# A change to a kernel

A Trainium2 kernel in Tile. Each change is traced through the code before it is run; then its result is given, and at the end why.

## The inputs

From the reference program:

~~~python
D_MODEL = 1024
BATCH = 1
SEQ = 2048
DEPTH = 2
HEAD_DIM = 64
ROT_DIM = HEAD_DIM // 4
ROPE_THETA = 500000.0
BLK = 128
DSW_HEADS = 8
DSW_WIDTH = DSW_HEADS * HEAD_DIM
DSW_PATTERNS = ((128, 1), (512, 4), (2048, 16))
DIFF_HEADS = 4
DIFF_QK_WIDTH = DIFF_HEADS * 2 * HEAD_DIM
DIFF_V_DIM = 2 * HEAD_DIM
DIFF_WIDTH = DIFF_HEADS * DIFF_V_DIM
ATT_SPLITS = (DSW_WIDTH, DSW_WIDTH, DSW_WIDTH, DSW_WIDTH,
              DIFF_QK_WIDTH, DIFF_QK_WIDTH, DIFF_WIDTH, DIFF_WIDTH)
ATT_IN = sum(ATT_SPLITS)
ATT_OUT_IN = DSW_WIDTH + DIFF_WIDTH
SGU_WIDTH = 2 * D_MODEL
SGU_GROUPS = 8
SGU_CHUNK = 128
SGU_IN = 3 * SGU_WIDTH
N_EVEN = (DEPTH + 1) // 2
N_ODD = DEPTH // 2
RMS_EPS = 1e-6
LN_EPS = 1e-5
NEG_INF = -1e30
kernel_name = "hybrid_dilated_diff_sgu_trunk"
_drawn_inputs = setup_inputs
def setup_inputs(seed: int = 0) -> dict:
    key = jax.random.key(seed)
    ks = jax.random.split(key, 20)
    nrm = jax.random.normal
    f32 = jnp.float32
    D = D_MODEL
    return {
        "x": nrm(ks[0], (BATCH, SEQ, D), f32),
        "att_norm": 1.0 + 0.02 * nrm(ks[1], (N_EVEN, D), f32),
        "att_w_in": nrm(ks[2], (N_EVEN, D, ATT_IN), f32) * D ** -0.5,
        "dsw_q_norm": 1.0 + 0.02 * nrm(ks[3], (N_EVEN, HEAD_DIM), f32),
        "dsw_k_norm": 1.0 + 0.02 * nrm(ks[4], (N_EVEN, HEAD_DIM), f32),
        "diff_q_norm": 1.0 + 0.02 * nrm(ks[5], (N_EVEN, HEAD_DIM), f32),
        "diff_k_norm": 1.0 + 0.02 * nrm(ks[6], (N_EVEN, HEAD_DIM), f32),
        "diff_lam_q1": 0.1 * nrm(ks[7], (N_EVEN, HEAD_DIM), f32),
        "diff_lam_k1": 0.1 * nrm(ks[8], (N_EVEN, HEAD_DIM), f32),
        "diff_lam_q2": 0.1 * nrm(ks[9], (N_EVEN, HEAD_DIM), f32),
        "diff_lam_k2": 0.1 * nrm(ks[10], (N_EVEN, HEAD_DIM), f32),
        "diff_subln": 1.0 + 0.02 * nrm(ks[11], (N_EVEN, DIFF_V_DIM), f32),
        "att_w_out": nrm(ks[12], (N_EVEN, ATT_OUT_IN, D), f32) * ATT_OUT_IN ** -0.5,
        "sgu_norm": 1.0 + 0.02 * nrm(ks[13], (N_ODD, D), f32),
        "sgu_w_in": nrm(ks[14], (N_ODD, D, SGU_IN), f32) * D ** -0.5,
        "sgu_ln_g": 1.0 + 0.02 * nrm(ks[15], (N_ODD, SGU_WIDTH), f32),
        "sgu_ln_b": 0.02 * nrm(ks[16], (N_ODD, SGU_WIDTH), f32),
        "sgu_w_s": nrm(ks[17], (N_ODD, SGU_GROUPS, SGU_CHUNK, SGU_CHUNK), f32) * SGU_CHUNK ** -0.5,
        "sgu_b_s": 1.0 + 0.1 * nrm(ks[18], (N_ODD, SGU_GROUPS, SGU_CHUNK), f32),
        "sgu_w_out": nrm(ks[19], (N_ODD, SGU_WIDTH, D), f32) * SGU_WIDTH ** -0.5,
    }
def setup_inputs(seed=0):
    import zlib
    import numpy as np
    out = dict(_drawn_inputs(seed))
    spreads = {}
    factors = {'att_norm': 3.384,
     'dsw_q_norm': 8.0,
     'dsw_k_norm': 8.0,
     'diff_q_norm': 7.192,
     'diff_k_norm': 7.098,
     'diff_lam_q1': 179.712,
     'diff_lam_k1': 34.912,
     'diff_lam_q2': 8.0,
     'diff_lam_k2': 8.0,
     'diff_subln': 7.424,
     'sgu_norm': 4.128,
     'sgu_ln_g': 63.322,
     'sgu_ln_b': 66.206,
     'sgu_b_s': 9.525}
    for name, (base, spread) in spreads.items():
        noise = np.random.default_rng([zlib.crc32(name.encode()), seed]).standard_normal(out[name].shape)
        drawn = base * np.exp(spread * noise) if base else spread * noise
        out[name] = __import__('jax').numpy.asarray(drawn.astype(out[name].dtype))
    for name, factor in factors.items():
        out[name] = (out[name] * factor).astype(out[name].dtype)
    return out
~~~

## The kernel

This version passes the check below. Parts that the changes do not touch are left out, as marked.

~~~python
import math
from contextlib import ExitStack
import concourse.bass as bass
import concourse.tile as tile
from concourse import mybir
from concourse.masks import make_identity
F32 = mybir.dt.float32
F32R = mybir.dt.float32r
I32 = mybir.dt.int32
AF = mybir.ActivationFunctionType
OP = mybir.AluOpType
AX = mybir.AxisListType
PSUM = bass.MemoryType.PSUM
DRAM = bass.MemoryType.DRAM
P = 128
D = 1024
S = 2048
NB = S // P
DC = D // P
HD = 64
ATT_IN = 4096
SW = 2048
SGU_IN = 3 * SW
SG = 8
RMS_EPS = 1e-6
LN_EPS = 1e-5
NEG = -1e30
# ... lines 28 to 33 stand in the diff
    return bass.AP(tensor=ap.tensor, offset=ap.offset, ap=[[0, P], [1, n]])
def _trunk(tc, a, out):
    nc = tc.nc
    V, A, T, G = nc.vector, nc.scalar, nc.tensor, nc.gpsimd
    with ExitStack() as top:
        cst = top.enter_context(tc.tile_pool(name="cst", bufs=1))
        dram = top.enter_context(tc.tile_pool(name="dram", bufs=1, space=DRAM))
        ident = cst.tile([P, P], F32, name="ident")
        make_identity(nc, ident)
        def rsqrt(pool, out_, ss, scale, eps, n):
            v = pool.tile([P, n], F32, name="rs_v", tag=f"rsv{n}", bufs=2)
            t = pool.tile([P, n], F32, name="rs_t", tag=f"rst{n}", bufs=2)
            V.tensor_scalar(v, ss, scale, eps, op0=OP.mult, op1=OP.add)
            V.tensor_scalar(out_.bitcast(I32), v.bitcast(I32), 1, None, op0=OP.logical_shift_right)
            V.tensor_scalar(out_.bitcast(I32), out_.bitcast(I32), -1.0, RSQRT_SEED, op0=OP.mult, op1=OP.add)
            V.tensor_scalar(v, v, -0.5, None, op0=OP.mult)
            for _ in range(3):
                V.tensor_mul(t, out_, out_)
                V.tensor_mul(t, t, v)
                V.scalar_tensor_tensor(out_, t, 1.5, out_, op0=OP.add, op1=OP.mult)
        def split(hi, lo, src, act=True):
            A.copy(hi, src)
            V.tensor_sub(lo, src, hi.bitcast(F32))
        hT_s = [dram.tile([2, P, D], F32, name=f"hT_{b}") for b in range(NB)]
        qk_s = [dram.tile([NB, P, 256], F32, name=f"qk_{c}") for c in range(8)]
# ... lines 59 to 64 stand in the diff
            def b8(name, shape, dt=F32):
                return w1.tile(shape, dt, name=name, tag="b8", bufs=5)
            gx = b8("gx", [P, D])
            nc.sync.dma_start(gx, _row_bcast(a["att_norm"], D))
            base = b8("rope", [P, 2, NB, 16])
            nc.sync.dma_start(base, a["rope"])
            gains = w1.tile([P, 4, 16], F32, name="gains")
            for i, nme in enumerate(("dsw_q_norm", "dsw_k_norm", "diff_q_norm", "diff_k_norm")):
                nc.sync.dma_start(gains[:, i], _row_bcast(a[nme], 16))
            tabs = w1.tile([P, 2, 2, NB, 2, 16], F32, name="tabs")
            for i in range(4):
                k, j = i // 2, i % 2
                gb = gains[:, i, None, :].to_broadcast([P, NB, 16])
                V.tensor_mul(tabs[:, k, 0, :, j], base[:, 0], gb)
                for s in range(2):
                    gs = gains[:, i, None, 8 - 8 * s:16 - 8 * s].to_broadcast([P, NB, 8])
# ... lines 81 to 89 left out
            for nme, (gq, gk) in (("dsw", ("dsw_q_norm", "dsw_k_norm")), ("diff", ("diff_q_norm", "diff_k_norm"))):
                cq = w1.tile([P, 2], F32, name=f"gc_{nme}")
                for hf in range(2):
                    for j, ap in enumerate((a[gq], a[gk])):
                        nc.sync.dma_start(cq[64 * hf:64 * hf + 64, j:j + 1],
                                          bass.AP(tensor=ap.tensor, offset=ap.offset, ap=[[1, 64], [1, 1]]))
                gcl = w1.tile([P, 1], F32, name=f"gcol_{nme}")
# ... lines 97 to 99 left out
                gcol.append(gcl)
# ... lines 101 to 114 left out
            def prep(b):
                xt = b8("xt", [P, D])
                nc.sync.dma_start(xt, a["x"][b * P:(b + 1) * P])
                ss = w1.tile([P, 1], F32, name="ss", tag="ss", bufs=2)
                sq = b8("sqx", [P, D])
                A.activation(sq, xt, AF.Square, accum_out=ss)
                rs = w1.tile([P, 1], F32, name="rs", tag="rs", bufs=2)
                rsqrt(w1, rs, ss, 1.0 / D, RMS_EPS, 1)
                V.scalar_tensor_tensor(xt, xt, rs, gx, op0=OP.mult, op1=OP.mult)
                hT = w1.tile([P, 2, DC, P], F32R, name="hT", tag="hT", bufs=HT_BUFS)
                for q in range(2):
                    pt = ps.tile([P, 4, P], F32, name="ptx", tag="ptq", bufs=1)
                    for i in range(4):
                        T.transpose(pt[:, i], xt[:, (4 * q + i) * P:(4 * q + i + 1) * P], ident)
                    split(hT[:, 0, 4 * q:4 * q + 4], hT[:, 1, 4 * q:4 * q + 4], pt)
                G.dma_start(hT_s[b].rearrange("s p e -> p s e"), hT.rearrange("p s c t -> p s (c t)").bitcast(F32))
                return hT
            def load_w(c):
                got = []
                for dc in range(DC):
                    raw = w1.tile([P, 512], F32, name="wr", tag="wr", bufs=2)
                    nc.sync.dma_start(raw, a["att_w_in"][c, P * dc:P * dc + P])
                    hi = w1.tile([P, 512], F32R, name="wh", tag="wh", bufs=W_BUFS)
                    lo = w1.tile([P, 512], F32R, name="wl", tag="wl", bufs=W_BUFS)
                    split(hi, lo, raw)
                    got.append((hi, lo))
                return got
            def norm_rope(raw, c, b):
                r4 = raw.rearrange("p b (g d) -> p (b g) d", d=HD)
                sq = w1.tile([P, 8, HD], F32, name="sqk", tag="sqk", bufs=1)
                A.activation(sq, r4, AF.Square)
                ss = w1.tile([P, 8], F32, name="ss8", tag="ss8", bufs=2)
                V.tensor_reduce(ss, sq, axis=AX.X, op=OP.add)
                rs = w1.tile([P, 8], F32, name="rs8", tag="rs8", bufs=2)
                rsqrt(w1, rs, ss, 1.0 / HD, RMS_EPS, 8)
                V.tensor_mul(r4, r4, rs[:, :, None].to_broadcast([P, 8, HD]))
                t1 = w1.tile([P, 2, 2, 2, 16], F32, name="t1", tag="t1", bufs=1)
                t2 = w1.tile([P, 2, 2, 2, 16], F32, name="t2", tag="t2", bufs=1)
                for i in range(2):
                    rot = raw[:, i].rearrange("p (k h d) -> p k h d", k=2, h=2)[:, :, :, 0:16]
                    ta, tb = (tabs[:, c // 4, j, b + i, :, None, :] for j in range(2))
                    V.tensor_mul(t1[:, i], rot, ta.to_broadcast([P, 2, 2, 16]))
                    for s in range(2):
                        V.tensor_mul(t2[:, i, :, :, 8 * s:8 * s + 8], rot[:, :, :, 8 - 8 * s:16 - 8 * s],
                                     tb[:, :, :, 8 * s:8 * s + 8].to_broadcast([P, 2, 2, 8]))
                V.tensor_add(r4[:, :, 0:16], t1.rearrange("p b k h d -> p (b k h) d"),
# ... lines 161 to 171 stand in the diff
                    pm = ps.tile([P, 512], F32, name="pm", tag="pm", bufs=2)
                    for dc in range(DC):
                        T.matmul(pm, hT[:, 0, dc], w[dc][0], start=dc == 0, stop=False)
                        T.matmul(pm, hT[:, 0, dc], w[dc][1], start=False, stop=False)
                        T.matmul(pm, hT[:, 1, dc], w[dc][0], start=False, stop=dc == DC - 1)
                    if b % 2 == 0:
                        raw = w1.tile([P, 2, 256], F32, name="raw", tag="raw", bufs=2)
                        vg = w1.tile([P, 2, 2, P], F32, name="vg", tag="vg", bufs=2)
                    A.copy(raw[:, b % 2], pm[:, 0:256])
                    A.copy(vg[:, b % 2, 0], pm[:, 256:384])
                    gt = vg[:, b % 2, 1]
                    A.activation(gt, pm[:, 384:512], AF.Tanh, scale=0.5)
                    V.scalar_tensor_tensor(gt, gt, 1.0, pm[:, 384:512], op0=OP.add, op1=OP.mult)
                    yield
                    if b % 2:
                        G.dma_start(vg_s[c][P * (b - 1):P * (b + 1)].rearrange("(b p) e -> p b e", p=P),
                                    vg.rearrange("p b k e -> p b (k e)"))
                        norm_rope(raw, c, b - 1)
            def build(c, i):
                gc = gcol[c // 4]
                qs = w1.tile([P, S], F32R, name="qs", tag="qs", bufs=2)
                kh = w1.tile([P, S], F32R, name="kh", tag="kh", bufs=2)
                kl = w1.tile([P, S], F32R, name="kl", tag="kl", bufs=2)
                for hf in range(2):
                    for isk in (1, 0):
                        rows = w1.tile([P, 8, 2, HD], F32, name="rows", tag="rows", bufs=2)
                        for d in range(2):
                            nc.sync.dma_start(rows[:, :, d], qk_s[c][8 * hf:8 * hf + 8, :, P * isk + HD * i:P * isk + HD * i + HD]
                                              .rearrange("b p e -> p b e"))
                        for q in range(2):
                            sl = slice(1024 * hf + 512 * q, 1024 * hf + 512 * q + 512)
                            pt = ps.tile([P, 512], F32, name="ptq", tag="ptq", bufs=1)
                            for j in range(4):
                                T.transpose(pt[:, P * j:P * j + P],
                                            rows[:, 4 * q + j].rearrange("p d e -> p (d e)"), ident)
                            if isk:
                                ko = [z[:, sl].rearrange("p (b r n) -> p b n r", b=4, r=4) for z in (kh, kl)]
                                split(ko[0], ko[1], pt.rearrange("p (b n r) -> p b n r", b=4, r=4))
                            else:
                                A.activation(qs[:, sl], pt, AF.Copy, scale=gc)
                                V.scalar_tensor_tensor(qs[64:, sl], pt[64:], gc[64:], qs[64:, sl].bitcast(F32),
                                                       op0=OP.mult, op1=OP.subtract)
                return qs, kh, kl
            def operands(unit, pat, n):
# ... lines 216 to 219 left out
                if pat == 1:
                    bb, r = n // 4, n % 4
                    lo = max(4 * bb - 4, 0)
                    rk = [z.rearrange("p (b r n) -> p r b n", b=NB, r=4)[:, r, lo:4 * bb + 4] for z in (kh, kl)]
                    return qs[:, 512 * bb + r:512 * bb + 512:4], rk, P if bb == 0 else 2 * P
                rk = [z.rearrange("p (b r n u) -> p r u b n", b=NB, r=4, u=4)[:, n % 4, n // 4] for z in (kh, kl)]
                return qs[:, n::16], rk, P
            def dsw_head(c, i, unit, vt):
# ... lines 228 to 231 left out
                for pat in (1, 0, 2):
                    for t0 in range(0, NB, 4):
                        um = u3[:, t0:t0 + 4] if pat == 2 else w1.tile([P, 4, 66], F32, name="um", tag="um", bufs=2)
                        pu = ps.tile([P, 4, 65], F32, name="pu", tag="pu", bufs=1)
                        for g0 in range(t0, t0 + 4, 2):
# ... lines 237 to 266 left out
                            for t in range(2):
                                nk = ws[t] // P
                                for k in range(nk):
                                    vb = g0 + t - (1, 4, 0)[pat] * (nk - 1 - k)
                                    T.matmul(pu[:, g0 - t0 + t], pTs[:, t, P * k:P * k + P],
                                             vt[pat][:, vb, 65 * i:65 * i + 65], start=k == 0, stop=k == nk - 1)
                        A.copy(um[:, :, 0:65], pu)
                        yield
                        if pat == 0:
                            G.dma_start(u_s[0][h][P * t0:P * t0 + 512].rearrange("(b p) e -> p b e", p=P), um)
                        elif pat == 1:
                            G.dma_start(u_s[1][h][P * t0:P * t0 + 512].rearrange("(p r) e -> p r e", r=4), um)
                u12 = b8("u12", [P, 2, NB, 66])
                for p in range(2):
                    nc.sync.dma_start(u12[:, p], u_s[p][h].rearrange("(p r) e -> p r e", r=NB))
                us = [u12[:, 0], u12[:, 1], u3]
                lc, vc = (0, slice(1, 65)) if i == 0 else (64, slice(0, 64))
                dm = w1.tile([P, 3, NB], F32, name="dm", tag="dm", bufs=2)
                mx = w1.tile([P, NB], F32, name="mx", tag="mx", bufs=2)
                lw = w1.tile([P, 3, NB], F32, name="lw", tag="lw", bufs=2)
                V.tensor_tensor(mx, us[0][:, :, 65], us[1][:, :, 65], op=OP.min)
                V.tensor_tensor(mx, mx, us[2][:, :, 65], op=OP.min)
                for p in range(3):
                    V.tensor_sub(dm[:, p], mx, us[p][:, :, 65])
                A.activation(dm, dm, AF.Exp)
                for p in range(3):
                    V.tensor_mul(lw[:, p], dm[:, p], us[p][:, :, lc])
                V.tensor_add(lw[:, 0], lw[:, 0], lw[:, 1])
                V.tensor_add(lw[:, 0], lw[:, 0], lw[:, 2])
                V.reciprocal(lw[:, 1], lw[:, 0])
                for p in range(3):
                    V.scalar_tensor_tensor(dm[:, p], dm[:, p], 0.5, lw[:, 1], op0=OP.mult, op1=OP.mult)
                    V.tensor_mul(us[p][:, :, vc], us[p][:, :, vc], dm[:, p, :, None].to_broadcast([P, NB, HD]))
                    if p:
                        V.tensor_add(us[0][:, :, vc], us[0][:, :, vc], us[p][:, :, vc])
                o = us[0][:, :, vc]
# ... lines 303 to 309 stand in the diff
                    nc.sync.dma_start(v[32 * r:32 * r + 32], z[r])
            def dsw_unit(c):
                vt = {}
                for pat in (1, 0, 2):
                    v = b8("vt", [P, NB, 130])
                    G.memset(v[:, :, 0::129], 1.0)
                    if pat == 0:
                        load_v(v[:, :, 1:129], c)
                    elif pat == 1:
# ... lines 319 to 321 left out
                    else:
                        nc.sync.dma_start(v[:, :, 1:129], vg_s[c][:, 0:P].rearrange("(q r) e -> q r e", r=NB))
                    vt[pat] = v
                for i in range(2):
                    u = build(c, i)
                    yield
                    yield from dsw_head(c, i, u, vt)
            def diff_unit(c):
                units = []
                for i in range(2):
                    units.append(build(c, i))
                    yield
                v = b8("vd", [P, NB, P])
                load_v(v, c)
                for i in range(NB):
                    if i % 4 == 0:
                        od = w1.tile([P, 4, P], F32, name="od", tag="od", bufs=2)
                        ss = w1.tile([P, 4], F32, name="ssd", tag="ssd", bufs=2)
                    L = P * (i + 1)
                    pr, ll = [], []
                    for qs, kh, kl in units:
# ... lines 343 to 346 left out
                        for k in range(nch):
# ... lines 348 to 350 left out
                            T.matmul(s_ps[:, :w], lq, kh[:, 512 * k:512 * k + w], start=True, stop=False)
                            T.matmul(s_ps[:, :w], lq, kl[:, 512 * k:512 * k + w], start=False, stop=True)
                            msk = md[:, 512 - w:] if k == nch - 1 else md[:, 0:1].to_broadcast([P, w])
                            V.tensor_tensor_reduce(sm[:, 512 * k:512 * k + w], s_ps[:, :w], msk, -0.125,
                                                   1e38 if k == 0 else nm[:, k - 1:k], OP.add, OP.min,
                                                   nm[:, k:k + 1])
                        A.activation(sm[:, :L], sm[:, :L], AF.Exp, bias=nm[:, nch - 1:nch], scale=-1.0,
                                     accum_out=lsum)
                        pr.append(sm)
                        ll.append(lsum)
                    cf = w1.tile([P, 1], F32, name="cf", tag="cf", bufs=2)
                    V.reciprocal(cf, ll[1])
                    V.tensor_scalar(cf, cf, ll[0], neglam, op0=OP.mult, op1=OP.mult)
                    V.scalar_tensor_tensor(pr[0][:, :L], pr[1][:, :L], cf, pr[0][:, :L], op0=OP.mult, op1=OP.add)
                    r0 = w1.tile([P, 1], F32, name="r0", tag="r0", bufs=2)
                    V.reciprocal(r0, ll[0])
                    po = ps.tile([P, P], F32, name="po", tag="pu", bufs=1)
                    for k4 in range(0, i + 1, 4):
                        n = min(4, i + 1 - k4)
                        pT = ps.tile([P, 4, P], F32, name="pTd", tag="pT", bufs=2)
                        for k in range(n):
                            T.transpose(pT[:, k], pr[0][:, P * (k4 + k):P * (k4 + k) + P], ident)
                        pTs = w1.tile([P, 4, P], F32, name="pTds", tag="pTs", bufs=3)
                        A.copy(pTs[:, :n], pT[:, :n])
                        for k in range(n):
                            T.matmul(po, pTs[:, k], v[:, k4 + k], start=k4 + k == 0, stop=k4 + k == i)
                    yield i + 1
                    V.tensor_scalar(od[:, i % 4], po, r0, None, op0=OP.mult)
                    sq = w1.tile([P, P], F32, name="sqd", tag="sqk", bufs=1)
                    A.activation(sq, od[:, i % 4], AF.Square, accum_out=ss[:, i % 4:i % 4 + 1])
                    if i % 4 == 3:
                        rs = w1.tile([P, 4], F32, name="rsd", tag="rsd", bufs=2)
                        rsqrt(w1, rs, ss, 1.0 / P, RMS_EPS, 4)
                        gt = w1.tile([P, 4, P], F32, name="gtd", tag="gtd", bufs=2)
                        rows = slice(P * (i - 3), P * (i + 1))
                        nc.sync.dma_start(gt, vg_s[c][rows, P:2 * P].rearrange("(b p) e -> p b e", p=P))
# ... lines 387 to 472 stand in the diff
                for q in range(0, kc, n):
                    raw = w1.tile([P, n, w], F32, name="wr", tag="wr", bufs=2)
                    nc.sync.dma_start(raw, src[:, q:q + n, c0:c0 + w])
                    hi = w1.tile([P, n, w], F32R, name="wh", tag="wh", bufs=6)
                    lo = w1.tile([P, n, w], F32R, name="wl", tag="wl", bufs=6)
# ... lines 478 to 539 stand in the diff
                        th = w1.tile([P, 512], F32, name="th", tag="ge", bufs=2)
# ... lines 541 to 552 stand in the diff
                        for n in range(2):
# ... lines 554 to 562 stand in the diff
def _host_constants():
    import numpy as np
    f = np.float32
    pos = np.arange(S, dtype=f)
    inv = f(1) / (f(500000.0) ** (np.arange(0, 16, 2, dtype=f) / f(16)))
    ang = pos[:, None] * inv[None]
    c, s = np.cos(ang), np.sin(ang)
    rope = np.stack([np.concatenate([c, c], 1), np.concatenate([-s, s], 1)], 0)
    rope = np.ascontiguousarray(rope.reshape(2, NB, P, 16).transpose(2, 0, 1, 3)).astype(f)
    q = np.arange(P)
# ... lines 573 to 578 left out
    return {"rope": rope, "mask1": band(pi1), "mask2": band(col),
            "tri": (q[:, None] <= q[None, :]).astype(f)}
def _unit_columns(w):
    return w.reshape(D, 2, 4, 4, P).transpose(1, 3, 0, 2, 4).reshape(8, D, 512)
def kernel(**inputs):
    import numpy as np
    import concourse.bacc as bacc
    from concourse.bass_utils import run_bass_kernel_spmd
    z = {k: np.asarray(v) for k, v in inputs.items()}
    arr = {
        "x": z["x"][0], "att_norm": z["att_norm"], "att_w_in": _unit_columns(z["att_w_in"][0]),
        "att_w_out": z["att_w_out"][0], "sgu_norm": z["sgu_norm"], "sgu_w_in": z["sgu_w_in"][0],
        "sgu_ln_g": z["sgu_ln_g"], "sgu_ln_b": z["sgu_ln_b"], "sgu_w_out": z["sgu_w_out"][0],
        "w_sT": z["sgu_w_s"][0].transpose(2, 0, 1), "b_sT": z["sgu_b_s"][0].T,
# ... lines 593 to 608 left out
~~~

## The check

Each version is built for the chip and then run in the instruction-level simulator with its race detector on. The run must end, and the outputs must be finite and agree with the reference within bounds. A version can fail by a data race, a semaphore race, a deadlock, NaN or inf, wrong values, a read of memory that it has not written, or a refusal by the build. The simulator fills memory that was never written with NaN and refuses most reads of bytes that still belong to an earlier tile. Tile gives a tile its slot at its first write; tiles of one tag take their slots in the order in which the code first writes them, while other ready work may be reordered; a deadlock over slots is found when the kernel is built. The race detector takes semaphore waits and drains, with what follows from them, as order. Queue order serves between TensorE's matmuls and transposes, except in the row-tile case below; on another engine it does not order a compute instruction's write after an earlier compute instruction's read, whatever the distance. It also counts as data races, when nothing orders them, two engines on one PSUM bank and 32-partition quadrant, reads included; two matmuls from different row tiles of one tiling mode into one bank and quadrant; and two Pool instructions in which different Q7 cores both read or both write the same 16 partitions, the cores being counted from each operand's start partition. A wait on an engine's compute instruction covers its earlier compute instructions. Most reads of SBUF or PSUM bytes last written under another tensor's name are refused, padding included.

## Change 1, to the kernel above

~~~diff
--- before.py
+++ after.py
@@ -28,6 +28,8 @@
 LAM_INIT = 0.8 - 0.6 * math.exp(-0.3 * 0)
 UNITS = (4, 0, 5, 1, 6, 2, 7, 3)
 HT_BUFS = 2
+LEAD = 4
+VS_BUFS = 2
 W_BUFS = 9
 RSQRT_SEED = float(0x5F3759DF)
 def _row_bcast(ap, n):
@@ -59,6 +61,9 @@
         vg_s = [dram.tile([S, 256], F32, name=f"vg_{c}") for c in range(8)]
         u_s = [[dram.tile([S, 66], F32, name=f"u{p}_{h}") for h in range(8)] for p in range(2)]
         y_s = dram.tile([S, D], F32, name="y_s")
+        yT_s = [dram.tile([2, P, D], F32, name=f"yT_{b}") for b in range(NB)]
+        x1p_s = [dram.tile([P, D], F32, name=f"x1p_{b}") for b in range(NB)]
+        ycol = {c: P * n for n, c in enumerate(UNITS)}
         with ExitStack() as st:
             w1 = st.enter_context(tc.tile_pool(name="A_w", bufs=1))
             ps = st.enter_context(tc.tile_pool(name="A_ps", bufs=1, space=PSUM))
@@ -161,11 +166,13 @@
                              t2.rearrange("p b k h d -> p (b k h) d"))
                 G.dma_start(qk_s[c][b:b + 2].rearrange("b p e -> p b e"), raw)
             def project(c):
+                first = c == UNITS[0]
+                nxt = prep(0) if first else None
                 w = load_w(c)
                 raw = None
                 for b in range(NB):
-                    if c == UNITS[0]:
-                        hT = prep(b)
+                    if first:
+                        hT, nxt = nxt, prep(b + 1) if b + 1 < NB else None
                     else:
                         hT = w1.tile([P, 2, DC, P], F32R, name="hT", tag="hT", bufs=HT_BUFS)
                         nc.sync.dma_start(hT.rearrange("p s c t -> p s (c t)").bitcast(F32), hT_s[b].rearrange("s p e -> p s e"))
@@ -303,7 +310,7 @@
                 gt = w1.tile([P, NB, HD], F32, name="gt", tag="gt", bufs=1)
                 nc.sync.dma_start(gt, vg_s[c][:, P + HD * i:P + HD * i + HD].rearrange("(p r) e -> p r e", r=NB))
                 V.tensor_mul(gt, gt, o)
-                G.dma_start(y_s[:, P * c + HD * i:P * c + HD * i + HD].rearrange("(p r) e -> p r e", r=NB), gt)
+                G.dma_start(y_s[:, ycol[c] + HD * i:ycol[c] + HD * i + HD].rearrange("(p r) e -> p r e", r=NB), gt)
             def load_v(v, c):
                 z = vg_s[c][:, 0:P].rearrange("(b n r) e -> r n b e", n=32, r=4)
                 for r in range(4):
@@ -387,86 +394,67 @@
                         V.tensor_mul(gt, gt, sg[:, None, :].to_broadcast([P, 4, P]))
                         V.tensor_mul(od, od, rs[:, :, None].to_broadcast([P, 4, P]))
                         V.tensor_mul(od, od, gt)
-                        G.dma_start(y_s[rows, P * c:P * c + P].rearrange("(b p) e -> p b e", p=P), od)
-            for _ in project(UNITS[0]):
-                pass
+                        G.dma_start(y_s[rows, ycol[c]:ycol[c] + P].rearrange("(b p) e -> p b e", p=P), od)
+            def out_partial():
+                for n in range(2):
+                    es = slice(512 * n, 512 * n + 512)
+                    w = []
+                    for c in UNITS[:7]:
+                        raw = w1.tile([P, 512], F32, name="wr", tag="wr", bufs=2)
+                        nc.sync.dma_start(raw, a["att_w_out"][P * c:P * c + P, es])
+                        hi = w1.tile([P, 512], F32R, name="wh", tag="wh", bufs=W_BUFS)
+                        lo = w1.tile([P, 512], F32R, name="wl", tag="wl", bufs=W_BUFS)
+                        split(hi, lo, raw)
+                        w.append((hi, lo))
+                    for b in range(NB):
+                        yT = w1.tile([P, 2, DC, P], F32R, name="yT", tag="hT", bufs=HT_BUFS)
+                        if n == 0:
+                            yt = w1.tile([P, 7, P], F32, name="yt", tag="rows", bufs=2)
+                            nc.sync.dma_start(yt.rearrange("p c e -> p (c e)"), y_s[P * b:P * b + P, 0:7 * P])
+                            for q, k in ((0, 4), (4, 3)):
+                                pt = ps.tile([P, 4, P], F32, name="pty", tag="ptq", bufs=1)
+                                for i in range(k):
+                                    T.transpose(pt[:, i], yt[:, q + i], ident)
+                                split(yT[:, 0, q:q + k], yT[:, 1, q:q + k], pt[:, :k])
+                            G.dma_start(yT_s[b].rearrange("s p e -> p s e")[:, :, 0:7 * P],
+                                        yT.rearrange("p s c t -> p s (c t)")[:, :, 0:7 * P].bitcast(F32))
+                        else:
+                            nc.sync.dma_start(yT.rearrange("p s c t -> p s (c t)")[:, :, 0:7 * P].bitcast(F32),
+                                              yT_s[b].rearrange("s p e -> p s e")[:, :, 0:7 * P])
+                        xr = w1.tile([P, 512], F32, name="xr", tag="raw", bufs=2)
+                        nc.sync.dma_start(xr, a["x"][P * b:P * b + P, es])
+                        pm = ps.tile([P, 512], F32, name="pmo", tag="pm", bufs=2)
+                        for i in range(7):
+                            T.matmul(pm, yT[:, 0, i], w[i][0], start=i == 0, stop=False)
+                            T.matmul(pm, yT[:, 0, i], w[i][1], start=False, stop=False)
+                            T.matmul(pm, yT[:, 1, i], w[i][0], start=False, stop=i == 6)
+                        V.tensor_add(xr, pm, xr)
+                        G.dma_start(x1p_s[b][:, es], xr)
+                        yield
+            def filler():
+                for c in UNITS:
+                    yield from project(c)
+                yield from out_partial()
+            fill, step = filler(), 0
             for n, c in enumerate(UNITS):
-                fill = project(UNITS[n + 1]) if n + 1 < 8 else iter(())
-                total, done, step = (28.0, 0.0, 0) if c < 4 else (8.0 + 136.0, 0.0, 0)
+                total, done = (30.0 if c < 4 else 8.0 + 136.0), 0.0
+                last = n == 7
+                base_ = 16 * (n + 1) + (0 if last else LEAD)
+                span = 32 if last else 16
                 for wgt in (dsw_unit(c) if c < 4 else diff_unit(c)):
-                    done += wgt or (1.0 if c < 4 else 4.0)
-                    while step < min(16, 17 * done / total):
+                    want = base_ + span * done / total
+                    while step < (want if last else min(want, 128)):
                         next(fill, None)
                         step += 1
-                for _ in fill:
-                    pass
+                    done += wgt or (1.0 if c < 4 else 4.0)
+            for _ in fill:
+                pass
         x1_s = [dram.tile([P, D], F32, name=f"x1_{b}") for b in range(NB)]
-        with ExitStack() as st:
-            w1 = st.enter_context(tc.tile_pool(name="C_w", bufs=1))
-            ps = st.enter_context(tc.tile_pool(name="C_ps", bufs=1, space=PSUM))
-            wo = [[w1.tile([P, 512], F32R, name=f"wo{k}_{c}") for c in range(16)] for k in range(2)]
-            for c in range(8):
-                raw = w1.tile([P, 2, 512], F32, name="wr", tag="wr", bufs=4)
-                nc.sync.dma_start(raw, a["att_w_out"][P * c:P * c + P].rearrange("p (n e) -> p n e", n=2))
-                for n in range(2):
-                    split(wo[0][2 * c + n], wo[1][2 * c + n], raw[:, n])
-            for b in range(NB):
-                yt = w1.tile([P, D], F32, name="yt", tag="yt", bufs=3)
-                nc.sync.dma_start(yt, y_s[b * P:(b + 1) * P])
-                xt = w1.tile([P, D], F32, name="xt", tag="xt", bufs=3)
-                nc.sync.dma_start(xt, a["x"][b * P:(b + 1) * P])
-                hi = w1.tile([P, DC, P], F32R, name="yTh", tag="yTh", bufs=3)
-                lo = w1.tile([P, DC, P], F32R, name="yTl", tag="yTl", bufs=3)
-                for q in range(2):
-                    pt = ps.tile([P, 4, P], F32, name="pty", tag="pty", bufs=2)
-                    for i in range(4):
-                        T.transpose(pt[:, i], yt[:, (4 * q + i) * P:(4 * q + i + 1) * P], ident)
-                    split(hi[:, 4 * q:4 * q + 4], lo[:, 4 * q:4 * q + 4], pt)
-                for n in range(2):
-                    pm = ps.tile([P, 512], F32, name="pmo", tag="pmo", bufs=4)
-                    for dc in range(DC):
-                        T.matmul(pm, hi[:, dc], wo[0][2 * dc + n], start=dc == 0, stop=False)
-                        T.matmul(pm, hi[:, dc], wo[1][2 * dc + n], start=False, stop=False)
-                        T.matmul(pm, lo[:, dc], wo[0][2 * dc + n], start=False, stop=dc == DC - 1)
-                    V.tensor_add(xt[:, 512 * n:512 * n + 512], pm, xt[:, 512 * n:512 * n + 512])
-                G.dma_start(x1_s[b], xt)
+        h2_s = [dram.tile([2, P, D], F32, name=f"h2_{b}") for b in range(NB)]
         with ExitStack() as st:
             w1 = st.enter_context(tc.tile_pool(name="D_w", bufs=1))
             ps = st.enter_context(tc.tile_pool(name="D_ps", bufs=1, space=PSUM))
             NG, GB = 4, 4
-            gx = w1.tile([P, D], F32, name="gx2")
-            nc.sync.dma_start(gx, _row_bcast(a["sgu_norm"], D))
-            lng = w1.tile([P, SW], F32, name="lng")
-            nc.sync.dma_start(lng, _row_bcast(a["sgu_ln_g"], SW))
-            lnb = w1.tile([P, SW], F32, name="lnb")
-            nc.sync.dma_start(lnb, _row_bcast(a["sgu_ln_b"], SW))
-            bs = w1.tile([P, SG], F32, name="bs")
-            nc.sync.dma_start(bs, a["b_sT"])
-            wsh = w1.tile([P, SG, P], F32R, name="wsh")
-            wsl = w1.tile([P, SG, P], F32R, name="wsl")
-            tri = w1.tile([P, P], F32, name="tri")
-            nc.sync.dma_start(tri, a["tri"])
-            wsr = w1.tile([P, SG, P], F32, name="wsr", tag="wr", bufs=2)
-            nc.sync.dma_start(wsr, a["w_sT"])
-            V.tensor_mul(wsr, wsr, tri[:, None, :].to_broadcast([P, SG, P]))
-            split(wsh, wsl, wsr)
-            def prep2(b):
-                xt = w1.tile([P, D], F32, name="x1t", tag="x1t", bufs=2)
-                nc.sync.dma_start(xt, x1_s[b])
-                sq = w1.tile([P, D], F32, name="sq1", tag="sq", bufs=1)
-                ss = w1.tile([P, 1], F32, name="ss", tag="ss", bufs=2)
-                A.activation(sq, xt, AF.Square, accum_out=ss)
-                rs = w1.tile([P, 1], F32, name="rs", tag="rs", bufs=2)
-                rsqrt(w1, rs, ss, 1.0 / D, RMS_EPS, 1)
-                V.scalar_tensor_tensor(sq, xt, rs, gx, op0=OP.mult, op1=OP.mult)
-                hi = w1.tile([P, DC, P], F32R, name="hTh", tag="hTh", bufs=GB)
-                lo = w1.tile([P, DC, P], F32R, name="hTl", tag="hTl", bufs=GB)
-                for q in range(2):
-                    pt = ps.tile([P, 4, P], F32, name="ptx", tag="ptx", bufs=1)
-                    for i in range(4):
-                        T.transpose(pt[:, i], sq[:, (4 * q + i) * P:(4 * q + i + 1) * P], ident)
-                    split(hi[:, 4 * q:4 * q + 4], lo[:, 4 * q:4 * q + 4], pt)
-                return hi, lo
             def load_w(src, kc, c0, w):
                 got = []
                 n = 1024 // w
@@ -478,62 +466,114 @@
                     split(hi, lo, raw)
                     got += [(hi[:, k], lo[:, k]) for k in range(n)]
                 return got
+            gx = w1.tile([P, D], F32, name="gx2")
+            nc.sync.dma_start(gx, _row_bcast(a["sgu_norm"], D))
+            wo = w1.tile([P, 2, D], F32R, name="wo")
+            lastw = w1.tile([P, D], F32, name="wr", tag="wr", bufs=2)
+            nc.sync.dma_start(lastw, a["att_w_out"][P * UNITS[7]:P * UNITS[7] + P])
+            split(wo[:, 0], wo[:, 1], lastw)
+            def finish(b):
+                yt = w1.tile([P, P], F32, name="yt", tag="yt", bufs=2)
+                nc.sync.dma_start(yt, y_s[P * b:P * b + P, 7 * P:8 * P])
+                xt = w1.tile([P, D], F32, name="x1t", tag="x1t", bufs=1)
+                nc.sync.dma_start(xt, x1p_s[b])
+                pt = ps.tile([P, 4, P], F32, name="pty", tag="ptx", bufs=1)
+                T.transpose(pt[:, 0], yt, ident)
+                yT = w1.tile([P, 2, P], F32R, name="yT", tag="yT", bufs=2)
+                split(yT[:, 0], yT[:, 1], pt[:, 0])
+                for n in range(2):
+                    es = slice(512 * n, 512 * n + 512)
+                    po = ps.tile([P, 512], F32, name="pof", tag="po", bufs=2)
+                    T.matmul(po, yT[:, 0], wo[:, 0, es], start=True, stop=False)
+                    T.matmul(po, yT[:, 0], wo[:, 1, es], start=False, stop=False)
+                    T.matmul(po, yT[:, 1], wo[:, 0, es], start=False, stop=True)
+                    V.tensor_add(xt[:, es], po, xt[:, es])
+                G.dma_start(x1_s[b], xt)
+                sq = w1.tile([P, D], F32, name="sq1", tag="sq", bufs=1)
+                ss = w1.tile([P, 1], F32, name="ss", tag="ss", bufs=2)
+                A.activation(sq, xt, AF.Square, accum_out=ss)
+                rs = w1.tile([P, 1], F32, name="rs", tag="rs", bufs=2)
+                rsqrt(w1, rs, ss, 1.0 / D, RMS_EPS, 1)
+                V.scalar_tensor_tensor(sq, xt, rs, gx, op0=OP.mult, op1=OP.mult)
+                hT = w1.tile([P, 2, DC, P], F32R, name="h2T", tag="h2T", bufs=1)
+                for q in range(2):
+                    pt = ps.tile([P, 4, P], F32, name="ptx", tag="ptx", bufs=1)
+                    for i in range(4):
+                        T.transpose(pt[:, i], sq[:, (4 * q + i) * P:(4 * q + i + 1) * P], ident)
+                    split(hT[:, 0, 4 * q:4 * q + 4], hT[:, 1, 4 * q:4 * q + 4], pt)
+                G.dma_start(h2_s[b].rearrange("s p e -> p s e"), hT.rearrange("p s c t -> p s (c t)").bitcast(F32))
             win = a["sgu_w_in"].rearrange("(c p) e -> p c e", p=P)
             wout = a["sgu_w_out"].rearrange("(c p) e -> p c e", p=P)
-            def proj(pm, h, w):
+            for b in range(GB):
+                finish(b)
+            bs = w1.tile([P, SG], F32, name="bs")
+            nc.sync.dma_start(bs, a["b_sT"])
+            wsp = w1.tile([P, 2, SG, P], F32R, name="wsp")
+            tri = w1.tile([P, P], F32, name="tri", tag="yt", bufs=2)
+            nc.sync.dma_start(tri, a["tri"])
+            wsr = w1.tile([P, SG, P], F32, name="wsr", tag="wr", bufs=2)
+            nc.sync.dma_start(wsr, a["w_sT"])
+            V.tensor_mul(wsr, wsr, tri[:, None, :].to_broadcast([P, SG, P]))
+            split(wsp[:, 0], wsp[:, 1], wsr)
+            def proj(pm, hT, w):
                 for dc in range(DC):
-                    T.matmul(pm, h[0][:, dc], w[dc][0], start=dc == 0, stop=False)
-                    T.matmul(pm, h[0][:, dc], w[dc][1], start=False, stop=False)
-                    T.matmul(pm, h[1][:, dc], w[dc][0], start=False, stop=dc == DC - 1)
+                    T.matmul(pm, hT[:, 0, dc], w[dc][0], start=dc == 0, stop=False)
+                    T.matmul(pm, hT[:, 0, dc], w[dc][1], start=False, stop=False)
+                    T.matmul(pm, hT[:, 1, dc], w[dc][0], start=False, stop=dc == DC - 1)
             for gi in range(NG):
                 blocks = range(GB * gi, GB * gi + GB)
+                ahead = iter(range(GB * (gi + 1), min(GB * (gi + 2), NB)))
                 hT, vv, st6, acc = {}, {}, {}, {}
                 for c in range(4):
                     w = load_w(win, DC, SW + 512 * c, 512)
                     for b in blocks:
                         if c == 0:
-                            hT[b] = prep2(b)
+                            hT[b] = w1.tile([P, 2, DC, P], F32R, name="hT", tag="hT", bufs=GB)
+                            nc.sync.dma_start(hT[b].rearrange("p s c t -> p s (c t)").bitcast(F32),
+                                              h2_s[b].rearrange("s p e -> p s e"))
                             vv[b] = w1.tile([P, SW], F32, name="vv", tag="vv", bufs=GB)
                             st6[b] = w1.tile([P, 4, 6], F32, name="st6", tag="st6", bufs=GB + 1)
                         pm = ps.tile([P, 512], F32, name="pm", tag="pm", bufs=3)
                         proj(pm, hT[b], w)
                         A.activation(vv[b][:, 512 * c:512 * c + 512], pm, AF.Gelu)
                         V.bn_stats(st6[b][:, c], vv[b][:, 512 * c:512 * c + 512])
-                        if c == 3:
-                            mv = w1.tile([P, 2], F32, name="mv", tag="mv", bufs=2)
-                            V.bn_aggr(mv, st6[b])
-                            rs = w1.tile([P, 1], F32, name="rs", tag="rs", bufs=2)
-                            rsqrt(w1, rs, mv[:, 1:2], 1.0, LN_EPS, 1)
-                            nmu = w1.tile([P, 1], F32, name="nmu", tag="nmu", bufs=2)
-                            V.tensor_scalar(nmu, mv[:, 0:1], -1.0, None, op0=OP.mult)
-                            for q in range(4):
-                                sl = slice(512 * q, 512 * q + 512)
-                                vn = w1.tile([P, 512], F32, name="vn", tag="vn", bufs=2)
-                                V.scalar_tensor_tensor(vn, vv[b][:, sl], nmu, lng[:, sl], op0=OP.add, op1=OP.mult)
-                                V.scalar_tensor_tensor(vn, vn, rs, lnb[:, sl], op0=OP.mult, op1=OP.add)
-                                vh = w1.tile([P, 512], F32R, name="vh", tag="vh", bufs=2)
-                                vl = w1.tile([P, 512], F32R, name="vl", tag="vl", bufs=2)
-                                split(vh, vl, vn)
-                                pp = ps.tile([P, 512], F32, name="pp", tag="pp", bufs=2)
-                                for k in range(2):
-                                    g = 2 * q + k
-                                    cs = slice(256 * k, 256 * k + 256)
-                                    T.matmul(pp[:, cs], wsh[:, g], vh[:, cs], start=True, stop=False)
-                                    T.matmul(pp[:, cs], wsh[:, g], vl[:, cs], start=False, stop=False)
-                                    T.matmul(pp[:, cs], wsl[:, g], vh[:, cs], start=False, stop=True)
-                                    A.activation(vv[b][:, 256 * g:256 * g + 256], pp[:, cs], AF.Identity,
-                                                 bias=bs[:, g:g + 1])
+                rstd, nmu = {}, {}
+                for b in blocks:
+                    mv = w1.tile([P, 2], F32, name="mv", tag="mv", bufs=2)
+                    V.bn_aggr(mv, st6[b])
+                    rstd[b] = w1.tile([P, 1], F32, name="rstd", tag="rstd", bufs=GB)
+                    rsqrt(w1, rstd[b], mv[:, 1:2], 1.0, LN_EPS, 1)
+                    nmu[b] = w1.tile([P, 1], F32, name="nmu", tag="nmu", bufs=GB)
+                    V.tensor_scalar(nmu[b], mv[:, 0:1], -1.0, None, op0=OP.mult)
                 for c in range(4):
                     sl = slice(512 * c, 512 * c + 512)
-                    w = load_w(win, DC, 512 * c, 512)
+                    ln = w1.tile([P, 2, 512], F32, name="ln", tag="ln", bufs=1)
+                    for k, nme in enumerate(("sgu_ln_g", "sgu_ln_b")):
+                        src = a[nme]
+                        nc.sync.dma_start(ln[:, k], bass.AP(tensor=src.tensor, offset=src.offset + 512 * c,
+                                                            ap=[[0, P], [1, 512]]))
+                    wu = load_w(win, DC, 512 * c, 512)
                     for b in blocks:
+                        vn = w1.tile([P, 512], F32, name="vn", tag="vn", bufs=2)
+                        V.scalar_tensor_tensor(vn, vv[b][:, sl], nmu[b], ln[:, 0], op0=OP.add, op1=OP.mult)
+                        V.scalar_tensor_tensor(vn, vn, rstd[b], ln[:, 1], op0=OP.mult, op1=OP.add)
+                        vs = w1.tile([P, 2, 512], F32R, name="vs", tag="vs", bufs=VS_BUFS)
+                        split(vs[:, 0], vs[:, 1], vn)
+                        pp = ps.tile([P, 512], F32, name="pp", tag="pp", bufs=2)
+                        for k in range(2):
+                            g = 2 * c + k
+                            cs = slice(256 * k, 256 * k + 256)
+                            T.matmul(pp[:, cs], wsp[:, 0, g], vs[:, 0, cs], start=True, stop=False)
+                            T.matmul(pp[:, cs], wsp[:, 0, g], vs[:, 1, cs], start=False, stop=False)
+                            T.matmul(pp[:, cs], wsp[:, 1, g], vs[:, 0, cs], start=False, stop=True)
+                            A.activation(vv[b][:, 256 * g:256 * g + 256], pp[:, cs], AF.Identity,
+                                         bias=bs[:, g:g + 1])
                         pm = ps.tile([P, 512], F32, name="pm", tag="pm", bufs=3)
-                        proj(pm, hT[b], w)
+                        proj(pm, hT[b], wu)
                         ge = w1.tile([P, 512], F32, name="ge", tag="ge", bufs=2)
                         A.activation(ge, pm, AF.Gelu)
                         V.scalar_tensor_tensor(vv[b][:, sl], ge, 0.5, vv[b][:, sl], op0=OP.mult, op1=OP.mult)
                     w = load_w(win, DC, 2 * SW + 512 * c, 512)
-                    wo2 = load_w(wout[:, 4 * c:4 * c + 4], 4, 0, 1024)
                     for b in blocks:
                         pm = ps.tile([P, 512], F32, name="pm", tag="pm", bufs=3)
                         proj(pm, hT[b], w)
@@ -541,12 +581,16 @@
                         A.activation(th, pm, AF.Tanh, scale=0.5)
                         V.scalar_tensor_tensor(th, th, 1.0, pm, op0=OP.add, op1=OP.mult)
                         V.tensor_mul(vv[b][:, sl], vv[b][:, sl], th)
+                    wo2 = load_w(wout[:, 4 * c:4 * c + 4], 4, 0, 1024)
+                    for nb in ahead:
+                        finish(nb)
+                        break
+                    for b in blocks:
                         pt = ps.tile([P, 4, P], F32, name="pty", tag="ptx", bufs=1)
                         for i in range(4):
                             T.transpose(pt[:, i], vv[b][:, 512 * c + P * i:512 * c + P * i + P], ident)
-                        yh = w1.tile([P, 4, P], F32R, name="yh", tag="yh", bufs=2)
-                        yl = w1.tile([P, 4, P], F32R, name="yl", tag="yl", bufs=2)
-                        split(yh, yl, pt)
+                        yT = w1.tile([P, 2, 4, P], F32R, name="yT2", tag="yT2", bufs=2)
+                        split(yT[:, 0], yT[:, 1], pt)
                         if c == 0:
                             acc[b] = w1.tile([P, D], F32, name="acc", tag="acc", bufs=GB)
                             nc.sync.dma_start(acc[b], x1_s[b])
@@ -554,9 +598,9 @@
                             es = slice(512 * n, 512 * n + 512)
                             po = ps.tile([P, 512], F32, name="po", tag="po", bufs=2)
                             for i in range(4):
-                                T.matmul(po, yh[:, i], wo2[i][0][:, es], start=i == 0, stop=False)
-                                T.matmul(po, yh[:, i], wo2[i][1][:, es], start=False, stop=False)
-                                T.matmul(po, yl[:, i], wo2[i][0][:, es], start=False, stop=i == 3)
+                                T.matmul(po, yT[:, 0, i], wo2[i][0][:, es], start=i == 0, stop=False)
+                                T.matmul(po, yT[:, 0, i], wo2[i][1][:, es], start=False, stop=False)
+                                T.matmul(po, yT[:, 1, i], wo2[i][0][:, es], start=False, stop=i == 3)
                             V.tensor_add(acc[b][:, es], po, acc[b][:, es])
                         if c == 3:
                             G.dma_start(out[b * P:(b + 1) * P], acc[b])
~~~

### Trace

1. Hunks in order.
   - Constants: `LEAD = 4`, `VS_BUFS = 2`.
   - DRAM: `yT_s`, `x1p_s` and the map `ycol`.
   - `project`: `prep(b + 1)` is taken one block ahead (tags `hT`, `ptq`, `b8`).
   - Writes to `y_s` use `ycol[c]` in `dsw_head` and `diff_unit`.
   - The loop `for _ in project(UNITS[0]): pass` goes. `out_partial` (tags `wr`, `wh`, `wl`, `hT`, `rows`, `raw`, `ptq`, `pm`) and `filler` come in. The drive loop is rewritten, with `done +=` now after the fill.
   - Phase C goes; `finish` in phase D takes its remainder (tags `yt`, `x1t`, `ptx`, `yT`, `po`, `sq`, `h2T`).
   - SGU: `hT` is reloaded from `h2_s`; the layer norm moves into the second loop over `c` (`ln`, `vs`, `pp`); `wo2` is loaded later; `ahead` drives `finish`.

2. `project` look-ahead. For `c == 4`, `nxt = prep(0)` runs before `load_w`; at b = 0 `hT` takes it and `prep(1)` is traced; at b = 15 the value is None. The conditional expression binds inside the tuple's second element, so the pair unpacks properly. Tag `hT` has two slots: block b and block b + 1. `prep(b + 1)` needs the slot of block b - 1, whose matmuls are already traced. That closes it.

3. `ycol`. UNITS is (4,0,5,1,6,2,7,3), so unit 4 goes to columns 0:128 and unit 3 to 896:1024. `out_partial` reads `0:7 * P`, with weight rows `P * c` for c in UNITS[:7], and `finish` reads `7 * P:8 * P` with rows for UNITS[7]. Columns and weight rows match in order.

4. Drive loop, first trip. Who writes `qk_s[4]` before unit 4 reads it? The only writer is `norm_rope`, by `G.dma_start(qk_s[c][b:b + 2]...`, called from `project`. The old code ran `project(UNITS[0])` to its end before the loop. Now `fill, step = filler(), 0` only creates a generator; no line of `project` has run.
   With n = 0, c = 4, the statement `for wgt in (dsw_unit(c) if c < 4 else diff_unit(c)):` first advances `diff_unit(4)` to its first `yield`, and only then enters the body. Before that yield stands `units.append(build(c, i))`.
   `build(4, 0)` issues `nc.sync.dma_start(rows[:, :, d], qk_s[c][8 * hf:8 * hf + 8, :, ...])` for hf = 0, 1, isk = 1, 0, d = 0, 1: eight loads covering all 16 blocks of `qk_s[4]`. The body then computes want = 16 + 4 + 0 = 20 and takes 20 steps, which write `qk_s[4]`, but those writes follow in program order.

5. Could Tile put the loads after the writes? Dependences follow traced accesses: a load traced first and a store traced later form a write after a read, so the store waits for the load. No earlier access to `qk_s[4]` is printed, and the tile is freshly allocated in the `dram` pool under its own name. The loads therefore meet bytes that nothing has written. The left-out lines 81 to 89 and 101 to 114 precede `prep`; they come before any call of `project`, the only printed producer of these values. The suspicion is not closed.

6. Is the order right for the next units? At n = 0 total = 144; before the last trip's body done = 128, want = 20 + 16 * 128 / 144 = 34.2, so step reaches 35. In `project` the store of blocks 14 and 15 follows the 16th `yield`, so unit 0's data is complete at the 33rd step. 35 covers it, so unit 0 starts on written data.

7. The last unit. At n = 6 the limit is `min(want, 128)`, so step is at most 128. `project(3)` covers steps 113 to 128, and its tail (`vg_s[3]` rows of blocks 14 and 15, and `norm_rope(raw, 3, 14)`) runs only at step 129. At n = 7, `dsw_unit(3)` advances first: it loads the `vt` tiles from `vg_s[3]` and calls `build(3, 0)` before its first yield. Those reads cover blocks 14 and 15, again before their store. It is a second place of the same kind.

8. `out_partial`. Does the `yT` tile carry unwritten bytes to a reader? Splits fill chunks 0 to 3 and 4 to 6; the store takes `0:7 * P` of each half, and the matmuls use i in 0 to 6. Chunk 7 is never read. For n = 1 the same 896 columns return from `yT_s`. `pt[:, :k]` with k = 3 reads only what was transposed. `yt` takes 3584 bytes in a 4096-byte `rows` slot, and `xr` 2048 bytes, the size of a `raw` slot. Steps beyond 128 occur only at n = 7, after the stores of units 4 to 7 and 0 to 2 into `y_s` were traced, so its reads are covered.

9. Phase D. PSUM tags: `ptx` 1, `po` 2, `pm` 3, `pp` 2. That is eight 2 KiB banks, and the Trainium skill's PSUM page gives eight per partition. In `finish`, `T.transpose(pt[:, 0], yt, ident)` fills chunk 0 and the split reads chunk 0 only. `V.tensor_add(xt[:, es], po, xt[:, es])` has one PSUM input, which is legal.

10. `ahead` at gi = 0 is 4 to 7; each c takes one by `break`, so `h2_s[4..7]` and `x1_s[4..7]` are written before gi = 1 reads them; at gi = 3 the range is empty. In the second loop `vv[b]` is normalised from the slice `sl` into `vn` and `vs`, then overwritten by the two 256-column activations; the later `V.scalar_tensor_tensor` reads that same slice. The two `pp` groups use disjoint columns and run one after the other, so the second `start` disturbs no open sum.

11. Weighing. Step 4 is met on every schedule, at the first attention unit: `rows` is loaded from `qk_s[4]` before any store to it exists. Step 7 repeats it for the last two blocks of unit 3. Such a version should be stopped as a read of never-written memory; NaN farther on would be its consequence, and a refusal at build by slot allocation is the less likely form. The forecast is an unwritten read.

Verdict before the run: it reads memory that it has not written, or goes out of bounds (chance of passing: 3 in 100).

### Result

The version produced NaN or inf.

~~~text
NonfiniteError: qk_4_85 has 65536 nan elements, 100%
~~~

## Trying a fix

Step 4 found it: qk_4_85 is the tensor of qk_s[4], and 65536 is one rows load, 8 * 128 * 64 elements, 100% unwritten. Advancing the filler to 16 * (n + 1) + 1 before each unit starts also mends step 7's tail.

~~~diff
--- before.py
+++ after.py
@@ -440,4 +440,7 @@
                 total, done = (30.0 if c < 4 else 8.0 + 136.0), 0.0
                 last = n == 7
+                while step < 16 * (n + 1) + 1:
+                    next(fill, None)
+                    step += 1
                 base_ = 16 * (n + 1) + (0 if last else LEAD)
                 span = 32 if last else 16
~~~

Step 17 finishes project(4) before diff_unit(4) starts, and step 129 finishes project(3) before dsw_unit(3). Step 129 also begins out_partial, but unit 7 has by then traced its last y_s store, so columns 0:896 are complete. No tile or buffer count is added. The remaining risk is a second fault in out_partial or phase D that the first NaN hid; their slots, banks and column ranges appear consistent. Chance of passing: 88 in 100.

The patched version passed the check.

The run confirms that projecting each unit before its first advance closes the NaN, and no second fault showed; the patched version was not run on a chip. It cures the fault: the loads now depend on traced stores. The change's lead and its merged output projection stay. All of `project(4)` and the first block of `project(0)` move ahead of `diff_unit(4)`, and unit 3's tail and the start of `out_partial` move ahead of `dsw_unit(3)`. No run tested step 129 alone. The `yield` before the stores in `project` is another place to mend the tail.

## Why change 1 failed

Dependences follow the order in which accesses are traced, so a load traced before its producer's store does not wait for it; the store waits for the load. That rule is how Tile tracks accesses; the check's description does not state it, and both runs agree with it. Before the change, `for _ in project(UNITS[0])` and the closing `for _ in fill` of every unit ran each projection to its end first. A chip would be harmed too: attention would use whatever bytes DRAM held (not run).

The trace in hindsight. The forecast named the right fault and place, but not its form: step 11 expected a refusal as an unwritten read, with NaN only farther on, and the run reported NaN in `qk_4` itself. Step 4 decided it, and step 5 closed the way out through reordering.

The recounts in steps 4, 6 and 7 agree with the code: eight loads, want = 20, 34.2 reaching 35, unit 0's data complete at step 33, and a limit of 128 against a store at step 129.

Step 6 worked out only unit 0; the step counts of the units driven by `dsw_unit` depend on the yields in `dsw_unit` and `dsw_head`. In the patched version the bound before each unit no longer rests on them. Step 5 leans on left-out lines 81 to 89 and 101 to 114; the NaN over a whole load shows that none of them had filled the bytes it read.

Step 7's second fault is real by the code, though the first run stopped before it. The patched version mends both places at once, so no run shows the second alone.

To carry over. When a producer becomes a lazily advanced generator, check that it has been stepped past every store that the consumer's next advance reads, the first advance included, since a `for` over the consumer runs it to its first `yield` before the body. Check also that the producer's final store lies before its last counted `yield`, or that one more step is taken.
